# A change to a kernel

A Trainium2 kernel in raw Bass. Each change is traced through the code before it is run; then its result is given, and at the end why.

## The inputs

From the reference program:

~~~python
D_MODEL = 1024
BATCH = 1
SEQ = 1024
DEPTH = 2
CONV_WIDTH = D_MODEL // 2
CONV_HEADS = 8
CONV_K = 3
POOL_WIDTH = D_MODEL // 2
POOL_WINDOWS = (2, 4, 8, 16)
POOL_GROUPS = len(POOL_WINDOWS)
POOL_GROUP_DIM = POOL_WIDTH // POOL_GROUPS
MIX_WIDTH = CONV_WIDTH + POOL_WIDTH
IN_COLS = 4 * CONV_WIDTH + 2 * POOL_WIDTH
NORM_EPS = 1e-6
DEPTH_2 = 1
CHUNK = 64
Q_BLOCK = 128
GMLP_BLOCK = 128
A_GROUPS = 4
A_GDIM = 64
A_WIDTH = A_GROUPS * A_GDIM
B_HEADS = 4
B_QK_DIM = 64
B_V_DIM = 2 * B_QK_DIM
B_WIDTH = B_HEADS * B_V_DIM
C_HEADS = 4
C_HEAD_DIM = 64
C_WIDTH = C_HEADS * C_HEAD_DIM
IDX_HEADS = 8
IDX_DIM = 32
TOPK_MAX = 256
MIX_WIDTH_2 = A_WIDTH + B_WIDTH + C_WIDTH
FFN_HIDDEN = -(-8 * D_MODEL // (3 * 256)) * 256
OFF_A_U = 0
OFF_A_V = OFF_A_U + A_WIDTH
OFF_B_Q = OFF_A_V + A_WIDTH
OFF_B_K = OFF_B_Q + B_HEADS * 2 * B_QK_DIM
OFF_B_V = OFF_B_K + B_HEADS * 2 * B_QK_DIM
OFF_C_Q = OFF_B_V + B_WIDTH
OFF_C_K = OFF_C_Q + C_WIDTH
OFF_C_V = OFF_C_K + C_WIDTH
def setup_inputs(seed=0):
    out = dict(first_inputs(seed))
    for name, value in second_inputs(seed + 1).items():
        if name != "x":
            out[name + "_2"] = value
    return out
def setup_inputs(seed=0):
    import zlib
    import numpy as np
    out = dict(_drawn_inputs(seed))
    spreads = {}
    factors = {'gmlp_b_s_2': 3.404,
     'gmlp_ln_g_2': 7.49,
     'gmlp_ln_b_2': 37.571,
     'lam_q1_2': 4.993,
     'lam_k1_2': 3.666,
     'lam_k2_2': 3.278,
     'diff_subln_g_2': 5.303,
     'ln1_b_2': 2.675,
     'ln2_b_2': 2.84}
    for name, (base, spread) in spreads.items():
        noise = np.random.default_rng([zlib.crc32(name.encode()), seed]).standard_normal(out[name].shape)
        drawn = base * np.exp(spread * noise) if base else spread * noise
        out[name] = jnp.asarray(drawn.astype(out[name].dtype))
    for name, factor in factors.items():
        out[name] = (out[name] * factor).astype(out[name].dtype)
    return out
~~~

## The kernel

This version passes the check below. Parts that the changes do not touch are left out, as marked.

~~~python
import math
from contextlib import ExitStack, contextmanager
import concourse.bass as bass
from concourse import mybir
FP32 = mybir.dt.float32
FP32R = mybir.dt.float32r
INT32 = mybir.dt.int32
BF16 = mybir.dt.bfloat16
ALU = mybir.AluOpType
ACT = mybir.ActivationFunctionType
AX = mybir.AxisListType
P = 128
D = 1024
T = 1024
KT = D // P
TT = T // P
HALF = 512
LAYERS = 2
# ... lines 19 to 95 left out
    at = sum(BITS_IN_V) + sum(k for n_, k in BITS_IN_UNIT.items() if n_ < n)
# ... lines 97 to 112 left out
        self.sem, self.base = sem, base
    def at(self, n):
        return self.sem, self.base + n
class Tally:
    def __init__(self, eng, sem, start=0):
        self.eng, self.sem, self.n, self.off = eng, sem, start, 0
    def did(self, instruction):
        instruction.then_inc(self.sem, 1)
        self.n += 1
        self.eng.wait_ge(self.sem, self.n + self.off)
# ... lines 123 to 138 left out
def build(nc, x, c, w_ada, b_ada, g_pre, w_in, w_conv, w_pool, pool_scale, w_out, g_post,
# ... lines 140 to 151 left out
    with ExitStack() as ctx:
        def sb(name, shape, dt=FP32):
            return ctx.enter_context(nc.sbuf_tensor(name, shape, dt))
        def sem(name):
            return ctx.enter_context(nc.semaphore(name))
# ... lines 157 to 172 left out
        mod = sb("mod", [P, LAYERS, 3 * KT])
        pre_gain = sb("pre_gain", [P, LAYERS, KT])
        post_gain = sb("post_gain", [P, LAYERS, KT])
# ... lines 176 to 192 left out
        with over() as t:
            xT = t("xT", [P, KT, T])
            yT = t("yT", [P, KT, T])
# ... lines 196 to 203 left out
            wpool_sb = t("wpool_sb", [P, LAYERS * len(WINDOWS), P])
            sq = t("sq", [P, T])
            sq_sum = t("sq_sum", [P, T])
# ... lines 207 to 279 left out
        index_w = sb("index_w", [P, TT, IH])
        bit_no = sb("bit_no", [P, 32], INT32)
        bit_val = sb("bit_val", [P, 32], INT32)
        thr = sb("thr", [P, N_TS], INT32)
        cand = sb("cand", [P, N_TS], INT32)
        low_mask, high_mask = sb("low_mask", [P, 1], INT32), sb("high_mask", [P, 1], INT32)
        flag = sb("flag", [P, N_TS], INT32)
        cnt, need, sign, thr_s = (sb(n, [P, N_TS]) for n in ("cnt", "need", "sign", "thr_s"))
        neg_max = sb("neg_max", [P, 3, 2, 2])
        q_scale = sb("q_scale", [P, 2])
        o_ss = sb("o_ss", [P, TT, BH])
        den = sb("den", [P, N_ITEMS, 2])
        o_den = win_fix[:, 0:2, :].rearrange("p a (t h) -> p (a t) h", h=BH)
        c_den = sb("c_den", [P, CH])
        den_r = sb("den_r", [P, 2])
        rstd_col = sb("rstd_col", [P, TT])
        table = sb("table", [P, 1])
        sqs = [sq, sq_odd]
        sqs2 = [sq2, silu_buf]
        rstd_diag = sq_sum
        late_piece, late_sum = [sq, sq_sum], sq_odd
        ada_sum, shift_sum = conv, u_buf
        scale_row, shift_row = cu[0:1, TAPS - 1:TAPS - 1 + T], p_buf[0:1, PAD:PAD + T]
        x_junk = [u_buf[:], gate_buf[:], gp_buf[:], sq[:], sq_odd[:], win_a[:, PAD:], win_b[:, PAD:], p_buf[:, PAD:]]
        bank = [ctx.enter_context(nc.psum_tensor(f"pair{i}", [P, T], FP32)) for i in range(4)]
        scale_cols, shift_cols = bank[0][:, 256:256 + KT], bank[3][:, 0:KT]
        shift_row_cols = bank[0][:, 288:288 + KT]
        raw_loaded = [sem(f"raw_loaded{s}") for s in range(2)]
        hi_ready, lo_ready, unit_done = sem("hi_ready"), sem("lo_ready"), sem("unit_done")
        par_loaded, small_loaded = sem("par_loaded"), sem("small_loaded")
        x_tile = [sem(f"x_tile{t}") for t in range(TT)]
        scale_loaded = [sem(f"scale_loaded{t}") for t in range(KT)]
        shift_loaded = x_tile
        c_loaded, x_squared, mod_ready = sem("c_loaded"), sem("x_squared"), sem("mod_ready")
        ada_used, ada_col = sem("ada_used"), sem("ada_col")
        row_summed, row_copied = sem("row_summed"), sem("row_copied")
        const_ready, id_ready = sem("const_ready"), sem("id_ready")
        par_T, par_ready, xT_done, xT_ready = sem("par_T"), sem("par_ready"), sem("xT_done"), sem("xT_ready")
        silu_c = sem("silu_c")
        s_hi, s_lo = sem("s_hi"), sem("s_lo")
        t_ready = sem("t_ready")
        u_copied, c_used, b_used, gate_done, p_copied, gp_done = (
            sem(n) for n in ("u_copied", "c_used", "b_used", "gate_done", "p_copied", "gp_done"))
        y_conv, pooled, mixed, y_pool, wpool_ready = (
            sem(n) for n in ("y_conv", "pooled", "mixed", "y_pool", "wpool_ready"))
        o_copied, sq_ready, sq_added = sem("o_copied"), sem("sq_ready"), sem("sq_added")
        xsq_ready, p_half, gp_half = sem("xsq_ready"), sem("p_half"), sem("gp_half")
        diag_ready, rstd_spread = sem("diag_ready"), sem("rstd_spread")
# ... lines 328 to 334 stand in the diff
        outT_done, out_copied, out_stored = sem("outT_done"), sem("out_copied"), sem("out_stored")
        tile_made, rows_loaded = sem("tile_made"), sem("rows_loaded")
        out_mean, out_sq, out_var, out_rstd = sem("out_mean"), sem("out_sq"), sem("out_var"), sem("out_rstd")
        tile_added, out_dve = sem("tile_added"), sem("out_dve")
        ROW_B_ADA = 0
        ROW_G_PRE = ROW_B_ADA + LAYERS * 3 * KT
        ROW_G_POST = ROW_G_PRE + LAYERS * KT
        ROW_CONV = ROW_G_POST + LAYERS * KT
        ROW_PSCALE = ROW_CONV + LAYERS * TAPS * CB
        N_ROWS = ROW_PSCALE + LAYERS * CB
        def rows(ap2d):
            return ap2d.rearrange("l (r p) -> (l r) p", p=P)
        def f32(ap):
            return ap.bitcast(FP32)
        UL = P1_UNITS + 2 * KT
        U_IDX = LAYERS * UL
        U_PROJ = U_IDX + 3
        U_OUT2 = U_PROJ + N_UNITS
        U_FFN = U_OUT2 + 2 * KT
        U_GU = U_FFN + 2 * SPLIT
        U_DOWN = U_GU + 2 * PAIRS
        N_DOWN = (len(GROUPS) - 1) * KT
        U_LAST = U_DOWN + N_DOWN
        ROW2_LN = [0, 2 * KT]
        ROW2_SUB = 4 * KT
        N_ROWS2 = ROW2_SUB + 1
        SP_X, SP_MIX = 4 * LAYERS * KT, (4 * LAYERS + 2) * KT
        SP_OB = SP_MIX + MIX_CHUNKS
        SP_X1 = SP_OB + 2 * BH
        (x_kept, iq_copied, ik_copied, iwT_done, iw_ready, score_mm, relu_done, score_added, p3_copied,
         vw_hi_done, vw_lo_done, vc_done, vc_copied, pool_lo, gm_loaded, wsT_done, wsT_copied, v_normed,
         ln_var, ln_rstd, gm_done, mix_ready, dist_ready, logits_done, ttr_done, exp_done, attn_ready,
         pT_done, pT_copied, pv_done, ob_taken, c_taken, ob_sum, ob_sq, ob_var, ob_rstd, sel_done) = (sem(n) for n in (
             "x_kept", "iq_copied", "ik_copied", "iwT_done", "iw_ready", "score_mm", "relu_done", "score_added",
             "p3_copied", "vw_hi_done", "vw_lo_done", "vc_done", "vc_copied", "pool_lo", "gm_loaded", "wsT_done",
             "wsT_copied", "v_normed", "ln_var", "ln_rstd", "gm_done", "mix_ready", "dist_ready", "logits_done",
             "ttr_done", "exp_done", "attn_ready", "pT_done", "pT_copied", "pv_done", "ob_taken", "c_taken",
             "ob_sum", "ob_sq", "ob_var", "ob_rstd", "sel_done"))
        vw_loaded = [sem(f"vw_loaded{n}") for n in range(2)]
        (x_back, z_ready, z_added, mean_mm, xc_ready, sq2_ready, sq2_added, var_mm, ln2_var, ln2_rstd, ln_t,
         acc_init, g_act, f_mul, f_hi_done, f_lo_done, acc_added, lam_loaded) = (sem(n) for n in (
             "x_back", "z_ready", "z_added", "mean_mm", "xc_ready", "sq2_ready", "sq2_added", "var_mm", "ln2_var",
             "ln2_rstd", "ln_t", "acc_init", "g_act", "f_mul", "f_hi_done", "f_lo_done", "acc_added",
             "lam_loaded"))
        late_summed = sem("late_summed")
        ADA_SUMS = len((1, 3, 5, 7)) + len((1, 3))
        y_diff, y_diff_hi, y_diff_lo, b_summed, b_hi, b_lo, b_done, b_p1 = (Again(s_, 16) for s_ in scale_loaded)
        b_p5, row1_kept, b_u2 = Again(xT_done, TT), Again(xT_ready, TT), Again(ada_used, ADA_SUMS)
        row1_made, b_u3, row2a_made, row2b_made = Again(row_summed, 2), Again(row_copied, 2), Again(ada_col, 3), Again(par_T, 1)
        x_stored, x_again = Again(c_loaded, 16), Again(lam_loaded, 16 * 4)
# ... lines 385 to 402 left out
        def half(a):
            return slice(a * HALF, (a + 1) * HALF)
# ... lines 405 to 509 left out
        D_RAW = {d: d_halves(xT[:, 2 * n], xT[:, 2 * n + 1]) for n, d in enumerate((T4, T1, T2, T3))}
# ... lines 511 to 534 left out
        def _(sp):
            for t in range(TT):
                sp.dma_start(yT[:, t, :], x[0, t * P:(t + 1) * P, :]).then_inc(x_tile[t], 16)
# ... lines 538 to 569 left out
            def load_out(l, n):
# ... lines 571 to 574 left out
                if n in (KT, KT + 3):
                    a = half(n // (KT + 1))
                    sp.wait_ge(*b_done.at(MS * last_of(l) + 5))
                    sp.dma_start(xT[:, :, a], x_one[:, :, a]).then_inc(x_again.sem, 16)
# ... lines 579 to 582 left out
            for l in range(LAYERS):
# ... lines 584 to 595 left out
                for n in range(2 * KT):
# ... lines 597 to 599 left out
                    if l == LAYERS - 1 and n in (KT + 2, KT + 3):
                        s_ = n - KT - 2
                        sp.wait_ge(late_col, 5)
                        sp.wait_ge(y_conv, 1 + CB * LAYERS)
                        sp.wait_ge(y_pool, 1 + CB * LAYERS)
# ... lines 605 to 611 left out
            sp.wait_ge(x_even, KT // 2 * 2 * LAYERS)
            sp.wait_ge(x_odd, KT // 2 * 2 * LAYERS)
            sp.dma_start(x_mid[:, :, half(1)], xT[:, :, half(1)]).then_inc(x_kept, 16)
# ... lines 615 to 718 left out
                    sp.dma_start(b_row[:], ln2_b.broadcast_to([P, D])).then_inc(rows_loaded, 16)
                if 2 <= q < 2 + FG // 2:
                    if q == 2:
                        sp.wait_ge(unit_done, 2 + U_LAST)
                    for f in (2 * q - 4, 2 * q - 3):
                        sp.dma_start(act_region[:, f, :], w_down_v[:, F_AT[-1] + f, :]).then_inc(wl_there(f)[0], 16)
            out_v = out[0].rearrange("(t p) f -> p t f", p=P)
            for n, t in enumerate(NORMED):
                sp.wait_ge(out_dve, n + 1)
                sp.dma_start(out_v[:, t, :], staged(t)).then_inc(out_stored, 16)
            for b in range(2):
                sp.wait_ge(out_dve, TT + b)
                sp.dma_start(out_v[:, TT - 1, half(b)], staged(TT - 1)[:, half(b)]).then_inc(out_stored, 16)
            sp.wait_ge(out_stored, 16 * (TT + 1))
        @block.gpsimd
        def _(pool):
            own = Tally(pool, pool_own)
            g = nc.gpsimd
            own.did(g.memset(identity[:], 0.0))
            own.did(g.affine_select(out=identity[:], in_=identity[:], compare_op=ALU.not_equal, fill=1.0,
                                    base=0, pattern=[[-1, P]], channel_multiplier=1))
            pool.sem_inc(id_ready, 1)
            own.did(g.memset(ones[:], 1.0))
            own.did(g.memset(cu[:, 0:TAPS - 1], 0.0))
            for b in (p_buf, win_a, win_b):
                own.did(g.memset(b[:, 0:PAD], 0.0))
            for k in range(len(WINDOWS) - 1):
                for i in range(CB):
                    own.did(g.memset(win_on[:, k, i:i + 1], 1.0 if i > k else 0.0))
            for i, w in enumerate(WINDOWS):
                own.did(g.memset(win_inv[:, i:i + 1], 1.0 / w))
            own.did(g.iota(iota_t[:], pattern=[[1, 16]], base=1, channel_multiplier=0,
                           allow_small_or_imprecise_dtypes=True))
            for i, w in enumerate(WINDOWS):
                own.did(g.tensor_scalar(win_fix[:, i, :], iota_t[:], float(w), 1.0 / w, ALU.min, ALU.mult))
            own.did(g.iota(bit_no[:], pattern=[[-1, 32]], base=BITS - 1, channel_multiplier=0))
            own.did(g.tensor_scalar(one_id[:], identity[:], MASKED, None, ALU.mult))
            for b in range(CH // 2):
                for m in range(2):
                    own.did(g.memset(q_scale[64 * m:64 * m + 64, b:b + 1], CD ** -0.5 / slope(2 * b + m)))
            pool.sem_inc(const_ready, 1)
            pool.wait_ge(rstd_spread, 2)
            pool.wait_ge(shift_loaded[KT - 1], 32)
            for n in range(KT):
                s_, t = divmod(n, KT)
                l, third = divmod(ADA_EARLY + s_, 3)
                if n >= 2:
                    pool.wait_ge(late_used, n - 1)
# ... lines 767 to 803 stand in the diff
                g.tensor_tensor(w_lo[u % 2][:], w_raw[u % 2][:], f32(w_hi[u % 2][:]), ALU.subtract)\
                    .then_inc(pool_lo, 1)
            for n in range(2):
                unit_lo(n)
            for s_ in range(2):
                pool.wait_ge(vw_hi_done, 3 + s_)
                g.tensor_tensor(vw_lo[:, 4 * s_:4 * s_ + 4, :], vw_raw[:, 4 * s_:4 * s_ + 4, :],
                                f32(vw_hi[:, 4 * s_:4 * s_ + 4, :]), ALU.subtract).then_inc(vw_lo_done, 1)
                unit_lo(2 + s_)
            pool.wait_ge(score_added, 4 * len(ROUNDS))
            g.iota(dist_bias[:], pattern=[[-1, T]], base=T - P, channel_multiplier=1,
                   allow_small_or_imprecise_dtypes=True).then_inc(dist_iota, 1)
            unit_lo(4)
            pool.wait_ge(dist_signed, 2)
            g.memset(dist_bias[0:CHUNK, T - CHUNK:T], MASKED).then_inc(dist_ready, 1)
            for n in range(5, N_UNITS):
                unit_lo(n)
            pool.wait_ge(c_taken, TT - 1)
            for n in range(N_UNITS, N_UNITS + 2):
                unit_lo(n)
            def z_sum(a, ks):
                for k in ks:
                    pool.wait_ge(z_ready, a * KT + k + 1)
                    if k == 0:
                        i = g.tensor_copy(sum2[:, half(a)], z[:, k, half(a)])
                    else:
                        pool.wait_ge(z_added, a * (KT - 1) + k)
                        i = g.tensor_tensor(sum2[:, half(a)], sum2[:, half(a)], z[:, k, half(a)], ALU.add)
                    i.then_inc(z_added, 1)
            def sq_sum2(a, ks):
                for k in ks:
                    pool.wait_ge(sq2_ready, a * KT + k + 1)
                    pool.wait_ge(sq2_added, a * (KT - 1) + k - 1)
                    g.tensor_tensor(sum2[:, half(a)], sum2[:, half(a)], sqs2[k % 2][:, half(a)], ALU.add)\
                     .then_inc(sq2_added, 1)
            z_sum(0, range(KT - 1))
            z_sum(1, range(1))
            sq_sum2(0, range(1, KT))
            z_sum(1, range(1, KT - 1))
            sq_sum2(1, range(1, ON_DVE))
        @block.scalar
        def _(act):
            own = Tally(act, act_own)
            act.dma_start(c_col[:], c.rearrange("b (p t) -> (b p) t", t=KT)).then_inc(c_loaded, 16)
            act.dma_start(params_raw[ROW_B_ADA:ROW_G_PRE, :], rows(b_ada)).then_inc(par_loaded, 16)
            act.dma_start(params_raw[ROW_G_PRE:ROW_G_POST, :], rows(g_pre)).then_inc(par_loaded, 16)
            act.dma_start(params_raw[ROW_G_POST:ROW_CONV, :], rows(g_post)).then_inc(par_loaded, 16)
            act.dma_start(params_raw[ROW_CONV:ROW_PSCALE, :],
                          w_conv.rearrange("l t (r p) -> (l t r) p", p=P)).then_inc(par_loaded, 16)
# ... lines 853 to 866 left out
            for t in range(TT):
                act.wait_ge(x_tile[t], 16)
                A(x_junk[t], yT[:, t, :], ACT.Square, accum_out=rstd_col[:, t:t + 1]).then_inc(x_squared, 1)
# ... lines 870 to 885 left out
            def in_hi(l, a, ks):
                for k in ks:
                    act.wait_ge(t_ready, (2 * l + a) * KT + k + 1)
                    A(act_hi[:, k, half(a)], yT[:, k, half(a)], ACT.Identity, bias=mod[:, l, k:k + 1]).then_inc(s_hi, 1)
            def y_hi(l, a, ks):
                for k in ks:
                    A(act_hi[:, k, half(a)], yT[:, k, half(a)], ACT.Copy).then_inc(s_hi, 1)
            def x_updated(l, a, k):
                act.wait_ge(x_odd if k % 2 else x_even, (2 * l + a) * (KT // 2) + k // 2 + 1)
            def x_squares(a, ks):
                for k in ks:
                    x_updated(0, a, k)
                    A(x_square(k), xT[:, k, half(a)], ACT.Square).then_inc(xsq_ready, 1)
            def x_hi(a, ks):
                for k in ks:
                    x_updated(1, a, k)
                    A(act_hi[:, k, half(a)], xT[:, k, half(a)], ACT.Copy).then_inc(s_hi, 1)
            def o_taken(l, a, d):
# ... lines 904 to 906 left out
                if d >= 2:
                    act.wait_ge(sq_added, (2 * l + a) * (KT - 1) + d - 1)
                A(sqs[d % 2][:, half(a)], o, ACT.Square).then_inc(sq_ready, 1)
                A(yT[:, d, half(a)], o, ACT.Copy).then_inc(o_copied, 1)
# ... lines 911 to 1010 left out
            def y1_hi(l, n):
# ... lines 1012 to 1017 left out
                A(act_hi[:, k, half(0)], yT[:, k, half(0)], ACT.Copy).then_inc(s_hi, 1)
# ... lines 1019 to 1074 left out
            for l in range(LAYERS):
                base, out0 = l * UL, l * UL + P1_UNITS
                for q in range(P1_ROLES):
# ... lines 1078 to 1084 left out
                    if l == 0 and q < KT // 2:
                        act.wait_ge(xT_ready, TT)
                        act.dma_start(x_one[:, 2 * q:2 * q + 2, :], xT[:, 2 * q:2 * q + 2, :]).then_inc(x_stored.sem, 16)
# ... lines 1088 to 1091 left out
                    if l and q == 2:
                        act.dma_start(x_one[:, :, half(1)], xT[:, :, half(1)]).then_inc(x_stored.sem, 16)
# ... lines 1094 to 1110 left out
                for d in range(KT):
# ... lines 1112 to 1117 left out
                    if l == 0 and d == 2:
                        act.dma_start(x_one[:, :, half(0)], xT[:, :, half(0)]).then_inc(x_stored.sem, 16)
# ... lines 1120 to 1125 left out
                    if l and d == 2:
                        act.dma_start(x_mid[:, :, half(0)], xT[:, :, half(0)]).then_inc(x_kept, 16)
# ... lines 1128 to 1280 left out
            def ln_squares(a, ks):
                for k in ks:
# ... lines 1283 to 1293 left out
            def x1_hi(a, ks):
                for k in ks:
# ... lines 1296 to 1471 left out
        def _(dve):
# ... lines 1473 to 1477 left out
            for t in range(TT):
                dve.wait_ge(xT_done, t + 1)
                v.tensor_copy(xT[:, :, t * P:(t + 1) * P], bank[1 + t % 2][:].rearrange("p (k c) -> p k c", c=P))\
# ... lines 1481 to 1540 left out
                                               params[:, ROW_G_PRE + l * KT:ROW_G_PRE + (l + 1) * KT],
                                               ALU.add, ALU.mult))
            def post(l):
                own.did(v.tensor_tensor(post_gain[:, l], mod[:, l, 2 * KT:3 * KT],
                                        params[:, ROW_G_POST + l * KT:ROW_G_POST + (l + 1) * KT], ALU.mult))
            pre(0)
            def late_pieces(j, ts):
                for t in ts:
                    dve.wait_ge(late_loaded[t % 2], j * (8 * KT) + 16 * (t // 2 + 1))
                    ada_add(late_sum, late_piece[t % 2][:], t, late_used)
                    dve.wait_ge(late_used, j * KT + t + 1)
            def late_add(m):
                s_, t = divmod(KT + m, KT)
                dve.wait_ge(*late_ready(m))
                ada_add(late_sums[s_], late_ring[m % LATE_RING], t, late_used)
                dve.wait_ge(late_used, KT + m + 1)
            def late_take(s_):
                dve.wait_ge(late_col, s_ + 2)
                at = (ADA_EARLY + s_) * KT
                v.tensor_tensor(mod_all[:, at:at + KT], late_columns[s_], params[:, ROW_B_ADA + at:ROW_B_ADA + at + KT],
                                ALU.add).then_inc(late_taken, 1)
                dve.wait_ge(late_taken, s_ + 2)
            def lo_at(u):
                dve.wait_ge(hi_ready, 1 + u + 2)
                v.tensor_tensor(w_lo[u % 2][:], w_raw[u % 2][:], f32(w_hi[u % 2][:]), ALU.subtract)\
                    .then_inc(lo_ready, 1)
            def lo_next(base, j, per, r):
                dve.wait_ge(hi_ready, 1 + base + per * j + r + 4)
                s_ = (base + r) % 2
                v.tensor_tensor(w_lo[s_][:], w_raw[s_][:], f32(w_hi[s_][:]), ALU.subtract)\
                    .then_inc(lo_ready, 1)
            def in_scale(l, a, ks):
                dve.wait_ge(rstd_spread, 1 + a if l == 0 else (4, 6)[a])
                for k in ks:
                    v.scalar_tensor_tensor(yT[:, k, half(a)], xT[:, k, half(a)], pre_gain[:, l, k:k + 1],
                                           bank[2][:, half(a)], ALU.mult, ALU.mult).then_inc(t_ready, 1)
            def in_lo(l, a, ks):
                for k in ks:
                    dve.wait_ge(s_hi, (4 * l + a) * KT + k + 1)
                    v.scalar_tensor_tensor(act_lo[:, k, half(a)], yT[:, k, half(a)], mod[:, l, k:k + 1],
                                           f32(act_hi[:, k, half(a)]), ALU.add, ALU.subtract).then_inc(s_lo, 1)
            def y_lo(l, a, ks):
                for k in ks:
                    dve.wait_ge(s_hi, (4 * l + 2 + a) * KT + k + 1)
                    v.tensor_tensor(act_lo[:, k, half(a)], yT[:, k, half(a)], f32(act_hi[:, k, half(a)]), ALU.subtract)\
                        .then_inc(s_lo, 1)
            def y_normed(l, a, ks):
                dve.wait_ge(rstd_spread, 2 + ((1, 3), (5, 6))[l][a])
                dve.wait_ge(o_copied, (2 * l + a + 1) * KT)
# ... lines 1590 to 1601 stand in the diff
                    v.tensor_tensor(act_lo[:, k, half(a)], xT[:, k, half(a)], f32(act_hi[:, k, half(a)]), ALU.subtract)\
                        .then_inc(s_lo, 1)
            def role(l, j, r, between=None, step=None):
                n = CB * l + j
                def col(row):
                    return params[:, bass.ds(row + j, 1)]
                if r == 1 and step != 1:
                    dve.wait_ge(u_copied, n + 1)
                    v.tensor_tensor(cu[:, TAPS - 1:], bank[1][:], u_buf[:], ALU.mult).then_inc(c_used, 1)
                if r == 1 and step != 0:
                    dve.wait_ge(c_used, 1 + n + 1)
                    tap = ROW_CONV + l * TAPS * CB
                    own.did(v.tensor_scalar(conv[:], cu[:, 0:T], col(tap), None, ALU.mult))
                    for k in range(1, TAPS):
                        own.did(v.scalar_tensor_tensor(conv[:], cu[:, k:k + T], col(tap + k * CB), conv[:],
                                                       ALU.mult, ALU.add))
                if r == 2:
                    v.tensor_tensor(conv[:], bank[2][:], conv[:], ALU.mult).then_inc(b_used, 1)
                    dve.wait_ge(b_used, n + 1)
                if r == 3:
                    dve.wait_ge(gate_done, 1 + n + 1)
                    v.tensor_tensor(yT[:, bass.ds(j, 1), :].rearrange("p a t -> p (a t)"), conv[:], gate_buf[:],
                                    ALU.mult).then_inc(y_conv, 1)
                if r == 4:
                    dve.wait_ge(p_copied, 1 + n + 1)
                    own.did(v.tensor_tensor(win_a[:, PAD:], p_buf[:, PAD:], p_buf[:, PAD - 1:PAD - 1 + T], ALU.add))
                    src, dst = win_a, win_b
                    for k in range(len(WINDOWS) - 1):
                        s = 2 << k
                        own.did(v.scalar_tensor_tensor(dst[:, PAD:], src[:, PAD - s:PAD - s + T],
                                                       win_on[:, k, bass.ds(j, 1)], src[:, PAD:],
                                                       ALU.mult, ALU.add))
                        src, dst = dst, src
                        if between and k == 1:
                            between()
                    own.did(v.tensor_tensor(src[:, PAD:PAD + 16], src[:, PAD:PAD + 16],
                                            win_fix[:, bass.ds(j, 1), :].rearrange("p a t -> p (a t)"), ALU.mult))
                    v.scalar_tensor_tensor(win_a[:, PAD:], src[:, PAD:], win_inv[:, bass.ds(j, 1)], p_buf[:, PAD:],
                                           ALU.mult, ALU.subtract).then_inc(pooled, 1)
                    dve.wait_ge(pooled, 1 + n + 1)
                if r == 5:
                    dve.wait_ge(gp_done, 1 + n + 1)
                    dve.wait_ge(mixed, 1 + n + 1)
                    v.scalar_tensor_tensor(yT[:, bass.ds(CB + j, 1), :].rearrange("p a t -> p (a t)"), bank[2][:],
                                           col(ROW_PSCALE + l * CB), gp_buf[:], ALU.mult, ALU.mult)\
                        .then_inc(y_pool, 1)
                    if l == 0:
                        late_take(0)
            def y_diffs(l, k):
                if k == 0:
                    dve.wait_ge(*x_stored.at((64, 96)[l]))
                y00, y01, y10, y11 = (yT[:, KB * n + k, half(a)] for n in range(2) for a in range(2))
# ... lines 1654 to 1705 left out
            def stage(p, step):
# ... lines 1707 to 1736 left out
                if kind == 2:
# ... lines 1738 to 1740 left out
                    if step == 1:
                        dve.wait_ge(b_used, n + 1)
                        dve.wait_ge(gate_done, 1 + n + 1)
                        v.tensor_tensor(yT[:, j, :], conv[:], gate_buf[:], ALU.mult).then_inc(y_conv, 1)
            def y1_lo(l, n):
# ... lines 1746 to 1748 left out
                v.tensor_tensor(act_lo[:, k, half(0)], yT[:, k, half(0)], f32(act_hi[:, k, half(0)]), ALU.subtract)                    .then_inc(s_lo, 1)
            def pool_out(p):
# ... lines 1751 to 1754 left out
                v.scalar_tensor_tensor(yT[:, CB + j, :], mix_bank(p)[:], params[:, at:at + 1], gp_buf[:],
# ... lines 1756 to 1829 left out
            for l in range(LAYERS):
                base, out0 = l * UL, l * UL + P1_UNITS
                if l == 0:
                    for q in range(P1_ROLES):
                        lo_at(base + q + 2)
                        if q == 0:
                            in_scale(0, 1, range(KT))
                        if q in (1, 2):
                            in_lo(0, 1, range(4 * (q - 1), 4 * q))
                        if q >= 3:
                            late_pieces(0, range(2 * (q - 3), 2 * (q - 2)))
                else:
                    lo_at(base + 2)
                    rooted(3, 1)
                    dve.wait_ge(*x_again.at(32))
                    y_normed(0, 1, range(2))
                    lo_at(base + 3)
                    y_normed(0, 1, range(2, 6))
                    lo_at(base + 4)
                    y_normed(0, 1, range(6, KT))
                    lo_at(base + 5)
                    rooted(4, 1)
                    in_scale(1, 1, range(2))
                    for k in range(2, KT):
                        in_lo(1, 1, range(k - 2, k - 1))
                        in_scale(1, 1, range(k, k + 1))
                        if k == 2:
                            lo_at(base + 6)
                        if k == 4:
                            lo_at(base + 7)
                    in_lo(1, 1, range(KT - 2, KT))
                dve.wait_ge(s_lo, (4 * l + 2) * KT)
                own.did(v.tensor_tensor(ln_b_diff[:], mod[:, l, KB:KT], mod[:, l, 0:KB], ALU.subtract))
                for q, r in enumerate((4, None, 1, 2, 3, 5)):
                    if l == 0 or q != 1:
                        lo_at(base + P1_ROLES + q + 2)
                    if r == 3:
                        y_diffs(l, 0)
                        dve.wait_ge(*y_diff.at(4 * KB * l + 4))
                    if r == 5:
                        y_diffs(l, 1)
                    role(l, 0, r, (lambda: lo_at(base + P1_ROLES + 3)) if l and q == 0 else None)
                    if l == 0 and r is None:
                        late_pieces(0, range(6, KT))
                block_turns(l)
                if l == 0:
                    dve.wait_ge(late_taken, 2)
                    post(0)
                for d in range(KT):
# ... lines 1879 to 1884 stand in the diff
                        late_add(m)
                for d in range(KT):
                    if l and d == 0:
# ... lines 1888 to 1893 stand in the diff
                        y_normed(l, 0, range(2))
                    if d == 1:
                        y_normed(l, 0, range(2, 6))
                    if d == 2:
                        y_normed(l, 0, range(6, KT))
                    for m in LATE_AT[l].get(KT + d, ()):
                        late_add(m)
                    if l == 0:
                        if d == 3:
                            rooted(2, 0)
                        if d == 4:
                            late_take(2)
                            pre(1)
                            in_scale(1, 0, range(6))
                        if d == 5:
                            in_scale(1, 0, range(6, KT))
                            in_lo(1, 0, range(4))
                        if d == 6:
                            in_lo(1, 0, range(4, KT))
                    else:
                        if d in (2, 3):
                            x_lo(0, range(4 * (d - 2), 4 * (d - 1)))
                        if d in (5, 6):
                            s_ = d - 5
                            dve.wait_ge(vw_hi_done, 1 + s_)
                            v.tensor_tensor(vw_lo[:, 4 * s_:4 * s_ + 4, :], vw_raw[:, 4 * s_:4 * s_ + 4, :],
                                            f32(vw_hi[:, 4 * s_:4 * s_ + 4, :]), ALU.subtract).then_inc(vw_lo_done, 1)
            rooted(6, 1)
            dve.wait_ge(*x_again.at(64))
            for k in range(KT):
                y_normed(1, 1, range(k, k + 1))
                if k >= 2:
                    x_lo(1, range(k - 2, k - 1))
            x_lo(1, range(KT - 2, KT))
            dve.wait_ge(lam_exp, 1)
            own.did(v.tensor_tensor(lam[:, 0:1], lam[:, 1:2], lam[:, 0:1], ALU.subtract))
            own.did(v.tensor_scalar(lam[:, 0:1], lam[:, 0:1], LAM_INIT, None, ALU.subtract))
            own.did(v.tensor_scalar(sub_gain[:], params2[:, ROW2_SUB:N_ROWS2], 1.0 - LAM_INIT, None, ALU.mult))
            own.did(v.memset(bit_val[:], 1))
            own.did(v.tensor_tensor(bit_val[:, 0:BITS], bit_val[:, 0:BITS], bit_no[:, 0:BITS],
                                    ALU.logical_shift_left))
            lo_next(U_IDX, 0, 2, 0)
            dve.wait_ge(iwT_done, 1)
            v.tensor_scalar(index_w[:], bank[3][:, 0:TT * 64].rearrange("p (t c) -> p t c", c=64)[:, :, ID:ID + IH],
                            (IH * ID) ** -0.5, None, ALU.mult).then_inc(iw_ready, 1)
            dve.wait_ge(iw_ready, 1)
            m = 0
            for n, (i, a, w, hh) in enumerate(ROUNDS):
# ... lines 1942 to 2172 left out
            def ln_center(a, ks):
                dve.wait_ge(mean_mm, a + 1)
                for k in ks:
# ... lines 2176 to 2187 left out
            def ln_scale(a, ks):
                dve.wait_ge(rstd2_spread, a + 1)
                for k in ks:
# ... lines 2191 to 2193 left out
            def x1_lo(a, ks):
                for k in ks:
# ... lines 2196 to 2469 left out
        def _(pe):
# ... lines 2471 to 2474 left out
            def x_turn(t):
# ... lines 2476 to 2478 left out
                for k in range(KT):
                    i = tr(bank[1 + t % 2][:, k * P:(k + 1) * P], yT[:, t, k * P:(k + 1) * P], identity[:])
# ... lines 2481 to 2520 left out
            def spread(a, n):
                pe.wait_ge(diag_ready, n)
                mm(bank[2][:, half(a)], ones[:], rstd_diag[:, half(a)], start=True, stop=True).then_inc(rstd_spread, 1)
# ... lines 2524 to 2627 left out
            def y_stat(l, a, chain):
                if a:
                    pe.wait_ge(late_taken, 4 + l)
                pe.wait_ge(sq_added, (2 * l + a + 1) * (KT - 1))
                token_cols(sq_sum, bank[3], a, True, False)
                pe.wait_ge(sq_ready, (2 * l + a + 1) * KT)
                token_cols(sqs[1], bank[3], a, False, True).then_inc(stat_done, 1)
# ... lines 2635 to 2737 left out
            for l in range(LAYERS):
# ... lines 2739 to 2824 left out
                        split_at(SP_X, k, False)
                    if t == 0 and k % 4 == 0:
                        pe.wait_ge(vw_hi_done, 2 * g + k // 4 + 1)
                        pe.wait_ge(vw_lo_done, 2 * g + k // 4 + 1)
                    if middle and k == KT // 2:
                        middle()
                    for c_, (x_, w) in enumerate(((act_hi, vw_hi), (act_hi, vw_lo), (act_lo, vw_hi))):
                        if n == 0 and c_ == 2:
                            split_at(SP_X, k, True)
                        i_ = mm(o, x_[:, k, t * P:(t + 1) * P], w[:, k, :], start=(k == 0 and c_ == 0),
                                stop=(k == KT - 1 and c_ == 2))
                    if k == KT - 1:
                        i_.then_inc(vc_done, 1)
                    for k_, n_ in between:
                        if k_ == k:
                            index_round(n_)
            def index_round(n):
                i, a, w, hh = ROUNDS[n]
                if n == 0:
                    pe.wait_ge(iq_copied, 2)
                    pe.wait_ge(ik_copied, 5)
                    for t in range(TT):
                        i_ = tr(bank[3][:, t * 64:(t + 1) * 64], index_tmp[:, t * P:(t + 1) * P], identity[0:64, 0:64])
                    i_.then_inc(iwT_done, 1)
                for g in range(4):
                    if n:
                        pe.wait_ge(relu_done, 4 * (n - 1) + g + 1)
                    at = slice(32 * g, 32 * g + 32)
                    mm(bank[1 + g // 2][:, (g % 2) * HALF:(g % 2) * HALF + w],
                       proj[at, S_IQ + hh, i * P:(i + 1) * P], proj[at, S_IK, a:a + w],
                       start=True, stop=True).then_inc(score_mm, 1)
            def unit(n, pair, between=()):
                u = U_PROJ + n
                pe.wait_ge(hi_ready, 1 + u + 2)
                pe.wait_ge(pool_lo, n + 1)
                for k in range(KT):
                    for w, a in ((w_hi, act_hi), (w_hi, act_lo), (w_lo, act_hi)):
                        for h in range(2):
                            i_ = mm(bank[pair][:, h * HALF:(h + 1) * HALF], w[u % 2][:, k, :],
                                    a[:, k, h * HALF:(h + 1) * HALF], start=(k == 0 and w is w_hi and a is act_hi),
                                    stop=(k == KT - 1 and w is w_lo))
                    if k == KT - 1:
                        i_.then_inc(unit_done, 1)
                    for s_, n_ in between:
                        if s_ // 2 == k:
                            index_round(n_)
            v_chunk(0)
            y_stat(1, 1, 6)
            v_chunk(1, middle=lambda: spread(1, 8))
# ... lines 2874 to 2880 stand in the diff
            product(U_IDX + 2, 0, 1)
            pe.wait_ge(iq_copied, 1)
            for t in range(4, TT):
                v_chunk(t, rounds_in(t - 4))
            pe.wait_ge(iw_ready, 1)
            unit(0, 3, rounds_in(4) + [(s_ + KT, n) for s_, n in rounds_in(5)])
            pe.wait_ge(vc_copied, TT)
            unit(1, 0)
            pe.wait_ge(relu_done, 4 * len(ROUNDS))
            for t in range(TT):
                v_chunk(TT + t)
            pe.wait_ge(gm_loaded, 16 * 7)
            for g in range(AG):
                i_ = tr(bank[2][:, g * P:(g + 1) * P], ws_raw[:, g, :], identity[:])
            i_.then_inc(wsT_done, 1)
            for n in range(2, N_UNITS):
                if n == 2:
                    pe.wait_ge(p3_copied, 2)
                elif n == 3:
                    pe.wait_ge(vc_copied, 3 * TT)
                else:
                    pe.wait_ge(p3_copied, n - 1)
                unit(n, n % 2)
                if n == MIX_AFTER:
                    pe.wait_ge(v_normed, 1)
                    for c_ in range(MIX_CHUNKS):
                        b, a = divmod(c_, 2)
                        for gg in range(2):
                            for t in range(HALF // P):
                                tt = a * (HALF // P) + t
                                i_ = mm(bank[2 + a][AD * gg:AD * (gg + 1), b * HALF + t * P:b * HALF + (t + 1) * P],
                                        av_nat[:, tt, (2 * b + gg) * AD:(2 * b + gg + 1) * AD], wsT[:, 2 * b + gg, :],
                                        start=True, stop=True)
                        i_.then_inc(gm_done, 1)
            pe.wait_ge(p3_copied, N_UNITS)
            def logits(q):
                item, a, w = PPS[q]
                i, it = divmod(item, ITEMS)
                if q >= 2:
                    pe.wait_ge(ttr_done, 2 * (q - 1))
                q_, k_ = (S_BQ + it, S_BK + it) if it < BH else (S_CQ + it - BH, S_CK + it - BH)
                picked = it >= BH and i >= SEL0
                off = (q % 2) * HALF
                if picked:
                    pe.wait_ge(sel_done, i - SEL0 + 1)
                    for m in range(2):
                        mm(bank[m][:, off:off + w], one_id[:], sel_bias[:, sel_at(i) + a:sel_at(i) + a + w],
                           start=True, stop=False)
# ... lines 2929 to 3121 left out
            def turn_rows(o, t, ks):
                for k in ks:
# ... lines 3124 to 3181 left out
~~~

## The check

Each version is built for the chip and then run in the instruction-level simulator with its race detector on. The run must end, and the outputs must be finite and agree with the reference within bounds. A version can fail by a data race, a semaphore race, a deadlock, NaN or inf, wrong values, a read of memory that it has not written, or a refusal by the build. The simulator fills memory that was never written with NaN and refuses most reads of bytes that still belong to an earlier tile.

## Change 1, to the kernel above

~~~diff
--- before.py
+++ after.py
@@ -328,7 +328,7 @@
         diag2_ready, rstd2_spread = sem("diag2_ready"), sem("rstd2_spread")
         late_loaded = [sem(f"late_loaded{n}") for n in range(2)]
         late_used, late_col, late_taken = sem("late_used"), sem("late_col"), sem("late_taken")
-        x_even, x_odd, y_scaled = sem("x_even"), sem("x_odd"), sem("y_scaled")
+        x_even, x_odd = sem("x_even"), sem("x_odd")
         stat_done, var_ready, rstd_ready = sem("stat_done"), sem("var_ready"), sem("rstd_ready")
         act_own, dve_own, pool_own = sem("act_own"), sem("dve_own"), sem("pool_own")
         lam_exp, dist_iota, dist_signed = sem("lam_exp"), sem("dist_iota"), sem("dist_signed")
@@ -767,37 +767,12 @@
                 pool.dma_start(late_piece[n % 2][:], w_ada_v[l, :, t, third * D:(third + 1) * D])\
                     .then_inc(late_loaded[n % 2], 16)
             pool.wait_ge(late_used, KT)
-            def y_sum(l, a, ks):
-                for k in ks:
-                    pool.wait_ge(sq_ready, (2 * l + a) * KT + k + 1)
-                    if k == 0:
-                        pool.wait_ge(rstd_spread, 2 if l == 0 else 6)
-                        i = g.tensor_copy(sq_sum[:, half(a)], sqs[0][:, half(a)])
-                    else:
-                        pool.wait_ge(sq_added, (2 * l + a) * (KT - 1) + k)
-                        i = g.tensor_tensor(sq_sum[:, half(a)], sq_sum[:, half(a)], sqs[k % 2][:, half(a)], ALU.add)
-                    i.then_inc(sq_added, 1)
-            def x_odds(l, a, ks):
-                for k in ks:
-                    pool.wait_ge(y_scaled, (2 * l + a) * (KT // 2) + k // 2 + 1)
-                    g.tensor_tensor(xT[:, k, half(a)], xT[:, k, half(a)], yT[:, k, half(a)], ALU.add).then_inc(x_odd, 1)
             for l in range(LAYERS):
                 for n in range(KT - 2):
                     pool.wait_ge(s_hi, (4 * l + 2) * KT + n + 1)
                     k = Y_ORDER[n]
                     g.tensor_tensor(act_lo[:, k, half(0)], yT[:, k, half(0)], f32(act_hi[:, k, half(0)]), ALU.subtract)\
                      .then_inc(s_lo, 1)
-                y_sum(l, 0, range(KT - 1))
-                y_sum(l, 1, range(1))
-                pool.wait_ge(*x_again.at(16 * (2 * l + 1)))
-                x_odds(l, 0, (1,))
-                y_sum(l, 1, range(1, 2))
-                x_odds(l, 0, (3, 5))
-                y_sum(l, 1, range(2, 3))
-                x_odds(l, 0, (7,))
-                y_sum(l, 1, range(3, KT - 1))
-                pool.wait_ge(*x_again.at(16 * (2 * l + 2)))
-                x_odds(l, 1, range(1, KT, 2))
             def unit_lo(n):
                 u = U_PROJ + n
                 pool.wait_ge(hi_ready, 1 + u + 2)
@@ -1590,12 +1565,18 @@
                 for k in ks:
                     i = v.scalar_tensor_tensor(yT[:, k, half(a)], yT[:, k, half(a)], post_gain[:, l, k:k + 1],
                                                bank[2][:, half(a)], ALU.mult, ALU.mult)
-                    if k % 2:
-                        i.then_inc(y_scaled, 1)
-                    else:
-                        own.did(i)
-                        v.tensor_tensor(xT[:, k, half(a)], xT[:, k, half(a)], yT[:, k, half(a)], ALU.add)\
-                            .then_inc(x_even, 1)
+                    own.did(i)
+                    v.tensor_tensor(xT[:, k, half(a)], xT[:, k, half(a)], yT[:, k, half(a)], ALU.add)\
+                        .then_inc(x_odd if k % 2 else x_even, 1)
+            def y_sum(l, a, k):
+                dve.wait_ge(sq_ready, (2 * l + a) * KT + k + 1)
+                if k == 0:
+                    dve.wait_ge(rstd_spread, 2 if l == 0 else 6)
+                    i = v.tensor_copy(sq_sum[:, half(a)], sqs[0][:, half(a)])
+                else:
+                    dve.wait_ge(sq_added, (2 * l + a) * (KT - 1) + k)
+                    i = v.tensor_tensor(sq_sum[:, half(a)], sq_sum[:, half(a)], sqs[k % 2][:, half(a)], ALU.add)
+                i.then_inc(sq_added, 1)
             def x_lo(a, ks):
                 for k in ks:
                     dve.wait_ge(s_hi, SP_X + a * KT + k + 1)
@@ -1879,6 +1860,8 @@
                     if l == 0 and d == KT - 1:
                         late_take(1)
                     lo_at(out0 + d + 2)
+                    if d:
+                        y_sum(l, 0, d - 1)
                     if d < 2:
                         y_lo(l, 1, range(4 * d, 4 * d + 4))
                     for m in LATE_AT[l].get(d, ()):
@@ -1888,6 +1871,8 @@
                         late_take(3)
                         post(1)
                     lo_at(out0 + KT + d + 2)
+                    if d:
+                        y_sum(l, 1, d - 1)
                     if d == 0:
                         rooted(1 if l == 0 else 5, 0)
                         dve.wait_ge(*x_again.at(16 * (2 * l + 1)))
@@ -2874,7 +2859,7 @@
             v_chunk(2)
             v_chunk(3)
             pe.wait_ge(o_copied, 4 * KT)
-            pe.wait_ge(y_scaled, 2 * LAYERS * (KT // 2))
+            pe.wait_ge(x_odd, 2 * LAYERS * (KT // 2))
             product(U_IDX, 0, 2, split=SP_X + KT)
             pe.wait_ge(vc_copied, 4)
             product(U_IDX + 1, 1, 0)
~~~

### Trace

1. Hunks in order.
 - (a) Semaphore `y_scaled` is removed.
 - (b) Pool loses `y_sum` (`sqs`, `sq_sum`, `sq_added`) and `x_odds` (`xT`, `yT`, `x_odd`), with their waits on `sq_ready`, `rstd_spread`, `y_scaled`, `x_again`.
 - (c) `y_normed` adds every k on Vector and increments `x_odd` or `x_even`. A Vector `y_sum(l, a, k)` appears.
 - (d) First output loop: `if d: y_sum(l, 0, d - 1)` after `lo_at`.
 - (e) Second loop: the same with a = 1.
 - (f) PE waits on `x_odd` in place of `y_scaled`, count 16.

2. Name and operands. The printed lines hold no other use of `y_scaled`; unprinted lines cannot be checked. The new Vector instructions are `tensor_copy` and `tensor_tensor` on FP32 SBUF slices of 512 columns, all 128 partitions, so both inputs start in quadrant 0. They are legal, and no input is in PSUM except `bank[2]` in the unchanged scaling.

3. Sum counts. For d = 1..7, k = 0..6, seven increments per (l, a), as before. For (0,0), `sq_added` goes 0 to 7. For (0,1) k = 3 waits 7 + 3 = 10, reached by its own k = 2. For (1,1) k = 6 waits 21 + 6 = 27 and then makes 28. PE's `y_stat` asks (2l+a+1)·7 = 7, 14, 21, 28. These agree, and only Vector increments the semaphore. The Trainium skill's Vector engine page says the pipeline drain alone does not make a same-engine read-after-write safe; the wait `sq_added >= (2l+a)*7+k` supplies that order for the accumulation.

4. Is `sqs` safe against the next square? ACT waits `(2*l+a)*(KT-1)+d-1` before square d. For d = 2 it needs one add, the k = 0 copy of `sqs[0]`; for d = 7 it needs six, through k = 5, the last reader of `sqs[1]`. Square 7 is read by PE alone. The count does not depend on which engine adds.

5. Is `sq_sum` free at k = 0? It is also `rstd_diag` and `late_piece[1]`.
 - The layer 0 copy waits `rstd_spread` 2, so both input spreads have read it. The late pieces in it were consumed by Vector, closed by `dve.wait_ge(late_used, j * KT + t + 1)`, and Pool's DMAs into it precede those waits.
 - Layer 1 waits 6. Numbers 3 and 4 read half 0 and 5 and 6 read half 1, by `y_normed`'s (3, 5) and `in_scale`'s (4, 6).
 - In the second loop `rooted(1, 0)`, `rooted(2, 0)` or, in layer 1, `rooted(5, 0)` takes half 0 while `y_sum(l, 1, ...)` writes half 1. PE's read of half 0 comes before the root through the statistics. No overlap.

6. The residual update. Each k now runs scale into `yT`, `own.did(i)` with a wait, then the add into `xT`. That wait closes the read of fresh `yT`. Four odd and four even increments per (l, a) give `x_odd` 4, 8, 12, 16. ACT's `x_updated(1,1,7)` needs 3·4 + 3 + 1 = 16; SP needs 4·2·2 = 16. `own` counts through its Tally, so the four more increments per call shift its own targets consistently; whether another engine waits on `dve_own` is not printed.

7. The dropped `x_again` waits. Pool waited 16, 32, 48, 64. Vector waits `16*(2*l+1)` at d = 0, giving 16 and 48, and 32 and 64 before `y_normed(0, 1)` and `y_normed(1, 1)`. All four reloads remain ordered before the adds.

8. PE's changed wait. `product(U_IDX, 0, 2)` overwrites `bank[2]`, read by the scalings. `x_odd` 16 comes from the k = 7 add of (1,1), issued after `own.did` of its scaling; every earlier scaling had its own wait. The bank is free then.

9. Did the removed Pool waits protect later Pool work? Layer 1 splits wait `s_hi >= 48 + n + 1`, made by ACT after it rewrote `act_hi` for the same stage. `unit_lo(0)` waits `hi_ready`, which the `w_hi` rewrite makes, and `vw_lo` waits `vw_hi_done` 3. Each has its own guard; ACT's waits behind these increments are partly unprinted.

10. Can Vector and ACT wait on each other in the first loop? At step d Vector does `lo_at(out0+d+2)`, then needs square d-1. Square d needs the add of k = d-2, which is at Vector step d-1, behind `hi_ready` for unit d+1. Weights at step d reach unit d+2, so square d-1 is two or more units behind. Step 1: k = 0. Step 4: k = 3, and ACT's square 5 waits on it. Step 7: k = 6. The extra work before the adds includes `y_lo` at steps 0 and 1: the add of k = 1 at step 2 follows `y_lo(l,1,4..7)`, and square 3 waits for that add. A cycle would form if ACT placed the last `y_hi(l,1)` after square 3. ACT's loop is not printed, so this remains open.

11. At l = 0, d = 7, `late_take(1)` waits `late_col` 3 before the k = 6 add. PE's `y_stat(0,0)` needs that add. If PE made that late column after `y_stat`, both would stop. Already `lo_at(out0+9)` stands behind `late_take(1)`, so the column comes before unit 9, and the statistic needs unit 7's square, so falls near unit 8. The order between them is in left-out PE lines.

12. The second loop. Vector: step 0 updates 0, 1; step 1 adds k = 0, then updates 2..5; step 2 adds k = 1, then updates 6, 7. Could ACT ask for update 2 before giving square 0? In the old Pool order update 1 already followed square 0, and update 3 followed square 1. ACT takes updates in k order, so square 0 stands before its use of 1, and square 1 before its use of 3. The new requirements, square 0 before 2 and square 1 before 6, are implied by those.

13. Step 3 has `rooted(2, 0)` after the add of k = 2, so squares through 4 can proceed; step 4 adds k = 3 before `late_take(2)` and `in_scale`. PE can then reach unit KT+6, whose older outputs have been taken. At l = 1 the last add, step 7, comes before `rooted(6, 1)`, so `y_stat(1,1,6)` gets its 28; `v_chunk(0)` gets `vw_lo_done` at steps 5 and 6. No cycle in the printed lines.

14. Weighing. Data order, counts and banks all close. The riskiest new access is Vector's write to `sq_sum`, closed by `dve.wait_ge(rstd_spread, 2 if l == 0 else 6)` and the `sq_added` waits. The residual danger is a deadlock through unprinted ACT or PE order in steps 10 and 11, with no printed line that makes it. The forecast is that this version passes, slower on Vector.

Verdict before the run: it passes the check (chance of passing: 80 in 100).

### Result

The version passed the check. It also gave the right result on a Trainium2 chip.

## Why change 1 passed

A near version deadlocked:

~~~text
DeadlockException: Deadlock detected!
simulate(): machine quiescent with 19 timeline(s) still parked — deadlock:
  core 0 I-1177: parked on SemWait { wait: SyncWait { sync_type: semaphore, id: 102, ant_name: Some("hi_ready"), wait_mode: sem_ge_imm, wait_value: Some(98), wait_reg: None }, receive_overhead_ns: 35 }
  core 0 I-13255: parked on SemWait { wait: SyncWait { sync_type: semaphore, id: 168, ant_name: Some("y_scaled"), wait_mode: sem_ge_imm, wait_value: Some(16), wait_reg: None }, receive_overhead_ns: 12 }
[cut]
~~~

From that version to this one:

~~~diff
--- before.py
+++ after.py
@@ -329,5 +329,5 @@
         late_loaded = [sem(f"late_loaded{n}") for n in range(2)]
         late_used, late_col, late_taken = sem("late_used"), sem("late_col"), sem("late_taken")
-        x_even, x_odd, y_scaled = sem("x_even"), sem("x_odd"), sem("y_scaled")
+        x_even, x_odd = sem("x_even"), sem("x_odd")
         stat_done, var_ready, rstd_ready = sem("stat_done"), sem("var_ready"), sem("rstd_ready")
         act_own, dve_own, pool_own = sem("act_own"), sem("dve_own"), sem("pool_own")
@@ -2860,5 +2860,5 @@
             v_chunk(3)
             pe.wait_ge(o_copied, 4 * KT)
-            pe.wait_ge(y_scaled, 2 * LAYERS * (KT // 2))
+            pe.wait_ge(x_odd, 2 * LAYERS * (KT // 2))
             product(U_IDX, 0, 2, split=SP_X + KT)
             pe.wait_ge(vc_copied, 4)
~~~

`y_normed` used to raise `y_scaled` for each odd k. Now it calls `own.did(i)`, adds into `xT` and raises `x_odd if k % 2 else x_even`. No printed line raises `y_scaled` any more, so every waiter had to move.

Pool's waiter went with `x_odds`. PE's became `pe.wait_ge(x_odd, 2 * LAYERS * (KT // 2))`, a target of 16. Four odd k in each of four (l, a) pairs give exactly 16. The last increment follows the wait on the last scaling, so `product(U_IDX, 0, 2, ...)` may overwrite `bank[2]`.

The near version kept `pe.wait_ge(y_scaled, 2 * LAYERS * (KT // 2))`. Its message shows `I-13255` parked on `y_scaled` with wait_value 16, the value of that line. The `hi_ready` wait for 98 is likely a follower, as are others in the cut part. The rule comes from code and message: a wait needs enough increments that still execute.

The moved sums keep their targets. Seven `sq_added` increments per (l, a) give 7, 14, 21 and 28, as `y_stat` asks. They also keep the `rstd_spread` wait, moved from Pool to `dve.wait_ge(rstd_spread, 2 if l == 0 else 6)`, before overwriting `sq_sum`.

The trace in hindsight. The forecast was right. Step 8 decided it: `x_odd` reaches 16 only after the last scaling has been waited for. Steps 3 and 5 close the moved sums.

Step 6 is false in "the four more increments per call": the four are per (l, a). A call with `range(2)` adds one, `range(2, 6)` two, `range(6, KT)` one, and the single-k calls zero or one. The conclusion about Tally stands.

Steps 10 and 11 left the ACT and PE order open on left-out lines. The pass settles that neither forms a deadlock in this version in the simulator, and the separate chip run gave the right result. Steps 9 and 12 also rested partly on left-out ACT order.

To carry over. When work moves between engines and its handoff semaphore loses its producer, find every remaining wait on that semaphore, including one on a third engine that guards buffer reuse. Check that the replacement reaches the same target only after the guarded read has completed.
